# A change to a kernel

A Trainium2 kernel in Tile. Each change is traced through the code before it is run; then its result is given, and at the end why.

## The inputs

From the reference program:

~~~python
D_MODEL = 1024
BATCH = 1
SEQ = 512
DEPTH = 1
SB_HEADS = 8
SB_HEAD_DIM = 64
SB_WIDTH = SB_HEADS * SB_HEAD_DIM
SB_BLOCK = 128
GLA_HEADS = 4
GLA_DK = 64
GLA_DV = 128
GLA_KW = GLA_HEADS * GLA_DK
GLA_VW = GLA_HEADS * GLA_DV
GLA_RANK = 16
GLA_TAU = 16.0
GLA_CHUNK = 64
D_FF = 2816
CONV_WIDTH = 3
EPS = 1e-6
IN_SIZES = (SB_WIDTH, SB_WIDTH, SB_WIDTH,
            GLA_KW, GLA_KW, GLA_VW, GLA_VW,
            GLA_RANK,
            D_MODEL, D_MODEL)
IN_TOTAL = sum(IN_SIZES)
DEPTH_2 = 2
GRID_W = 64
POOL_WINDOWS = (2, 4, 8, 16)
N_POOL_GROUPS = 4
POOL_GROUP_DIM = D_MODEL // 8
POOL_DIM = N_POOL_GROUPS * POOL_GROUP_DIM
ATT_HEADS = 8
ATT_KV_HEADS = 2
ATT_HEAD_DIM = D_MODEL // 16
ATT_Q_DIM = ATT_HEADS * ATT_HEAD_DIM
ATT_KV_DIM = ATT_KV_HEADS * ATT_HEAD_DIM
Q_BLOCK = 128
ROPE_THETA = 10000.0
EVEN_IN_DIM = POOL_DIM + ATT_Q_DIM + 2 * ATT_KV_DIM
EVEN_MIX_DIM = POOL_DIM + ATT_Q_DIM
MLSTM_HEADS = 8
MLSTM_QK_DIM = D_MODEL // 16
N_GATES = 4 * MLSTM_HEADS
def setup_inputs(seed=0):
    out = dict(first_inputs(seed))
    for name, value in second_inputs(seed + 1).items():
        if name != "x":
            out[name + "_2"] = value
    return out
def setup_inputs(seed=0):
    import zlib
    import numpy as np
    out = dict(_drawn_inputs(seed))
    spreads = {}
    factors = {'norm_mix_g': 2.862,
     'b_gate': 8.0,
     'b_alpha': 3.321,
     'gla_norm_g': 7.572,
     'norm_ffn_g': 3.556,
     'conv_b': 8.0,
     'ev_b_pool_2': 5.955,
     'ev_q_gain_2': 8.0,
     'ev_k_gain_2': 8.0,
     'od_conv_b_2': 24.249}
    for name, (base, spread) in spreads.items():
        noise = np.random.default_rng([zlib.crc32(name.encode()), seed]).standard_normal(out[name].shape)
        drawn = base * np.exp(spread * noise) if base else spread * noise
        out[name] = __import__('jax').numpy.asarray(drawn.astype(out[name].dtype))
    for name, factor in factors.items():
        out[name] = (out[name] * factor).astype(out[name].dtype)
    return out
~~~

## The kernel

This version passes the check below. Parts that the changes do not touch are left out, as marked.

~~~python
from contextlib import ExitStack
import numpy as np
import concourse.bass as bass
import concourse.tile as tile
from concourse import mybir
from concourse._compat import with_exitstack
F32 = mybir.dt.float32
F32R = mybir.dt.float32r
U32 = mybir.dt.uint32
AF = mybir.ActivationFunctionType
ALU = mybir.AluOpType
AX = mybir.AxisListType
P = 128
D = 1024
T = 512
KC = D // P
TB = T // P
FF = 2816
NF = FF // P
EPS = 1e-6
# ... lines 21 to 26 stand in the diff
def _k_major(units, key, src, layer, cols, kc=KC):
    for k in range(0, kc, 2):
        units.append(((key, k // 2), src, layer, [(kk * P, cols) for kk in (k, k + 1)]))
def _columns(units, key, src, layer, cols, kc=KC):
    units.append((key, src, layer, [(k * P, cols) for k in range(kc)]))
def _ffn_units(units, name, a, g, o):
    for half, (i0, i1) in enumerate(HALVES):
        for i in range(i0, i1):
            if half == 0 and i < 2:
                if i == 0:
                    for k in range(0, KC, 2):
# ... lines 38 to 42 left out
                        units.append(((name, "first", k // 2), None, None, bl))
                continue
# ... lines 45 to 51 stand in the diff
    u = []
# ... lines 53 to 63 stand in the diff
    for n in range(KC):
        for j in range(2):
# ... lines 66 to 80 left out
    for n in range(KC):
        c = _r(n * P, n * P + P)
        bl = [(k * P, c) for k in range(4)]
        for g in range(4):
            bl.append((np.concatenate([512 + 64 * h + _r(0, 64) for h in (g, 4 + g)]), c))
# ... lines 86 to 92 stand in the diff
    _k_major(u, ("ov", 1), "od_w_in_2", 0, _r(1536, 2048))
    for p in range(4):
# ... lines 95 to 102 left out
PLAN = plan()
def _blocks(unit):
    key, src, layer, bl = unit
    for b in bl:
        yield b if len(b) == 4 else (b[0], b[1], src, layer)
WIDTHS = [sum(len(b[1]) for b in _blocks(u)) for u in PLAN]
# ... lines 109 to 111 left out
    for unit, off, width in zip(PLAN, OFFS, WIDTHS):
        v = tape[off * P:(off + width) * P].reshape(P, width)
        c0 = 0
# ... lines 115 to 134 left out
    for name, (c0, c) in PCOL.items():
# ... lines 136 to 153 left out
    rot = np.zeros((P, P))
# ... lines 155 to 166 left out
        lo, hi = np.clip(t - w // 2, 0, T), np.clip(t + w - w // 2, 0, T)
        ic.append(np.tile((1.0 / (hi - lo))[None, :], (P, 1)))
    c["icount"] = np.concatenate(ic, 1)
    scan = np.ones((P, T))
# ... lines 171 to 173 left out
def chunk_mask():
    i = np.arange(P)
    m = (i[:, None] <= i[None, :]) & (i[:, None] // 64 == i[None, :] // 64)
    return np.tile(m.astype(np.uint32), (1, 4))
CONST = constants()
COFF, _n = {}, 0
# ... lines 180 to 190 stand in the diff
            i = self.n_raw
            w = WIDTHS[i]
# ... lines 193 to 197 left out
    def split(self, upto):
        while self.n_split < min(upto, len(PLAN)):
# ... lines 200 to 211 stand in the diff
        assert PLAN[i][0] == key, (PLAN[i][0], key)
# ... lines 213 to 227 stand in the diff
            psum.pop("stack").close()
            psum.clear()
        st = ExitStack()
# ... lines 231 to 245 stand in the diff
        c0 = PCOL[name][0] + i
        return pt[rows, c0:c0 + n]
    def const_tile(pool, name, rows=P, tag=None):
        c0, w = COFF[name]
# ... lines 250 to 256 stand in the diff
    V.memset(epst, EPS)
    def rounded(pool, src, name):
        t = pool.tile(list(src.shape), F32R, name=f"r_{name}", tag=f"r_{name}")
        V.tensor_copy(out=t, in_=src)
        return t
    W = Stream(nc, tape, raw_p, spl_p)
    W.load(4)
    xh = [pers.tile([P, T], F32R, name=f"xh{c}") for c in range(KC)]
    xl = [pers.tile([P, T], F32R, name=f"xl{c}") for c in range(KC)]
    mod = [pers.tile([P, 48], F32, name=f"mod{l}") for l in range(2)]
    mraw = [pers.tile([P, 48], F32, name=f"mraw{l}") for l in range(2)]
    def mm3(ps, w, x, start, stop):
# ... lines 269 to 279 stand in the diff
    def split_ps(src, hi, lo, scale=1.0):
        A.activation(out=hi, in_=src, func=AF.Copy, scale=scale)
        if scale == 1.0:
            V.tensor_tensor(out=lo, in0=src, in1=hi.bitcast(F32), op=ALU.subtract)
        else:
            V.scalar_tensor_tensor(out=lo, in0=src, scalar=scale, in1=hi.bitcast(F32), op0=ALU.mult, op1=ALU.subtract)
    def rms_scale(ps, name):
        r = tmp.tile([P, T], F32, name=name, tag="rstd")
        A.activation(out=r, in_=ps, func=AF.Ln, bias=epst[:, 0:1])
        A.activation(out=r, in_=r, func=AF.Exp, scale=-0.5)
# ... lines 290 to 292 left out
    def sigmoid_sb(out, in_):
        A.activation(out=out, in_=in_, func=AF.Exp, scale=-1.0)
        A.activation(out=out, in_=out, func=AF.Ln, bias=1.0)
# ... lines 296 to 371 stand in the diff
        cbt = pool.tile([P, D], F32, name="cbt", tag="adaw", bufs=3)
        nc.scalar.dma_start(out=cbt, in_=cb)
        A.activation(out=scb, in_=cbt, func=AF.Silu)
        return scb
    def ada_steps(n, pool, scb):
        for _ in range(min(n, len(ada_q))):
# ... lines 378 to 382 left out
            if j == 47:
                V.tensor_tensor(out=mod[l], in0=mraw[l], in1=pc("ada_b_2", 48 * l, 48), op=ALU.add)
# ... lines 385 to 391 stand in the diff
            scb = condition(pool) if ada_q else None
            gh = [big.tile([P, T], F32R, name=f"gh{i}") for i in range(11)]
            gl = [big.tile([P, T], F32R, name=f"gl{i}") for i in range(11)]
            for half, (i0, i1) in enumerate(HALVES):
# ... lines 396 to 402 stand in the diff
                        project(pa, W.get((name, "a", i)))
                        project(pg, W.get((name, "g", i)))
# ... lines 405 to 430 stand in the diff
    for c in range(4, 8):
        oh[c], ol[c] = osp.tile([P, T], F32R, name=f"oh{c}"), osp.tile([P, T], F32R, name=f"ol{c}")
    gla = mixc.enter_context(ExitStack())
# ... lines 434 to 458 stand in the diff
        V.tensor_scalar(out=a, in0=ps, scalar1=pc("b_alpha", c), scalar2=None, op0=ALU.add)
        V.tensor_scalar(out=e, in0=a, scalar1=-80.0, scalar2=None, op0=ALU.max)
        A.activation(out=e, in_=e, func=AF.Exp, scale=-1.0)
        A.activation(out=e, in_=e, func=AF.Ln, bias=1.0)
        V.scalar_tensor_tensor(out=a, in0=e, scalar=-1.0, in1=a, op0=ALU.mult, op1=ALU.min)
        cum = g2.tile([P, T], F32, name="cum", tag="g_t2")
        V.tensor_tensor_scan(out=cum, data0=scanm, data1=a, initial=0.0, op0=ALU.mult, op1=ALU.add)
# ... lines 466 to 468 left out
        A.activation(out=eq, in_=cum, func=AF.Exp, scale=1.0 / 16.0)
        A.activation(out=ei, in_=cum, func=AF.Exp, scale=-1.0 / 16.0)
        c3 = cum.rearrange("p (n c) -> p n c", c=64)
        V.tensor_tensor(out=ee.rearrange("p (n c) -> p n c", c=64), in0=c3[:, :, 63:64].to_broadcast([P, 8, 64]),
                        in1=c3, op=ALU.subtract)
        A.activation(out=ee, in_=ee, func=AF.Exp, scale=1.0 / 16.0)
# ... lines 475 to 480 stand in the diff
        project(ps, W.get(("gq", c)))
        t = gE[c][0]
        V.scalar_tensor_tensor(out=t, in0=ps, scalar=0.125, in1=gE[c][0], op0=ALU.mult, op1=ALU.mult)
        gq.append(t)
    for c in range(2):
        ps = bank("ps_gk")
        project(ps, W.get(("gk", c)))
        t = gE[c][1]
        V.tensor_tensor(out=t, in0=ps, in1=gE[c][1], op=ALU.mult)
        gki.append(t)
# ... lines 491 to 510 stand in the diff
            return dss[n % 2][rows, (n // 2) * P:(n // 2 + 1) * P]
# ... lines 512 to 517 left out
        for n in range(7):
            if n == 0:
                V.tensor_copy(out=st[:, 1, :], in_=ds(n))
            else:
                V.scalar_tensor_tensor(out=st[:, n + 1, :], in0=st[:, n, :], scalar=gE[c][3][:, n:n + 1], in1=ds(n),
                                       op0=ALU.mult, op1=ALU.add)
# ... lines 524 to 530 stand in the diff
            am = attm[hd % 2]
            V.copy_predicated(out=am, mask=cmk, data=at)
            po = bank("ps_go", "g")
            for b in range(TB):
                s = slice(b * P, b * P + P)
                PE.matmul(po[:, s], gv[b][:, hd * P:(hd + 1) * P], am[:, s], start=True, stop=False)
                for n in (2 * b, 2 * b + 1):
                    q = slice(64 * n, 64 * n + 64)
# ... lines 539 to 556 stand in the diff
    rc = {}
    for k in ("negtri", "negones", "strict"):
        rc[k] = rounded(sp1, const_tile(sp1, k), k)
    rc["ident"] = rounded(sp1, cn["ident"], "ident")
# ... lines 561 to 573 stand in the diff
            z = [bank("ps_z", "z") for _ in range(3)]
# ... lines 575 to 606 left out
            for j in range(4):
                o, t0 = SBJ[j]
# ... lines 609 to 618 stand in the diff
    yh = [bp.tile([P, T], F32R, name=f"yh{c}") for c in range(KC)]
    yl = [bp.tile([P, T], F32R, name=f"yl{c}") for c in range(KC)]
    for n in range(KC):
# ... lines 622 to 628 left out
        u = W.get(("br", n))
# ... lines 630 to 649 stand in the diff
        V.scalar_tensor_tensor(out=c[:, 1:], in0=pa[:, :T - 1], scalar=pc("conv_w", 22 + i), in1=c[:, 1:],
                               op0=ALU.mult, op1=ALU.add)
        V.scalar_tensor_tensor(out=c[:, 2:], in0=pa[:, :T - 2], scalar=pc("conv_w", i), in1=c[:, 2:],
                               op0=ALU.mult, op1=ALU.add)
# ... lines 654 to 683 stand in the diff
    ropes = ev.enter_context(ExitStack())
    ep = ropes.enter_context(tc.tile_pool(name="ep", bufs=1, side="right"))
# ... lines 686 to 692 stand in the diff
        A.activation(out=t[:, PAD:T + PAD], in_=ps, func=AF.Copy)
# ... lines 694 to 709 stand in the diff
        split_sb(t, hi, lo)
    table("natural_log_exp_and_others")
    ekh, ekl = e1.tile([P, T], F32R, name="ekh"), e1.tile([P, T], F32R, name="ekl")
    ps = bank("ps_ek")
# ... lines 714 to 718 left out
    ps = bank("ps_ev")
# ... lines 720 to 726 stand in the diff
        for kv in range(2):
# ... lines 728 to 732 left out
        ps = bank("ps_eq")
# ... lines 734 to 736 left out
    for g, w in enumerate(POOL_W):
# ... lines 738 to 747 left out
        V.tensor_tensor(out=t, in0=cur[:, o:o + T], in1=icount[:, g * T:(g + 1) * T], op=ALU.mult)
        V.tensor_tensor(out=t, in0=t, in1=ups[g][:, PAD:PAD + T], op=ALU.subtract)
# ... lines 750 to 762 stand in the diff
    for g in range(4):
        po = bank("ps_eo", "o")
        for kv in range(2):
# ... lines 766 to 784 left out
                    PE.transpose(pt_ps[:, tb * P:(tb + 1) * P], ptile[tb][:, sb * P:(sb + 1) * P], cn["ident"])
                split_ps(pt_ps, pth[sb], ptl[sb])
            for sb in range(TB):
                mm3(po, (evh[sb][:, kv, :], evl[sb][:, kv, :]), (pth[sb], ptl[sb]),
# ... lines 789 to 802 stand in the diff
    def up1(pool, i, pa, pg, gh, gl):
        c = pool.tile([P, T], F32, name="cv", tag="cv")
# ... lines 805 to 824 stand in the diff
            for i in range(4):
# ... lines 826 to 840 stand in the diff
                        op0=ALU.add)
        V.tensor_scalar(out=ge, in0=gf, scalar1=-80.0, scalar2=None, op0=ALU.max)
        A.activation(out=ge, in_=ge, func=AF.Exp, scale=-1.0)
        A.activation(out=ge, in_=ge, func=AF.Ln, bias=1.0)
        V.scalar_tensor_tensor(out=gf, in0=ge, scalar=-1.0, in1=gf, op0=ALU.mult, op1=ALU.min)
# ... lines 846 to 855 left out
        V.tensor_tensor(out=gi, in0=gi, in1=cums, op=ALU.subtract)
# ... lines 857 to 859 left out
        V.scalar_tensor_tensor(out=cums, in0=cums, scalar=-1.0, in1=mx, op0=ALU.mult, op1=ALU.subtract)
        V.tensor_scalar(out=mx, in0=mx, scalar1=-1.0, scalar2=None, op0=ALU.mult)
# ... lines 862 to 866 left out
        for tb in range(TB):
# ... lines 868 to 873 left out
        ones = o1.tile([P, P], F32R, name="ones")
# ... lines 875 to 881 stand in the diff
            PE.matmul(ps, sel[:R, j:j + 1].to_broadcast([R, P]), gr_[nm][i], start=(i == 0), stop=(i == 1))
# ... lines 883 to 885 left out
    outs = {}
# ... lines 887 to 893 stand in the diff
                return pc("od_conv_w_2", 8 * i + c)
# ... lines 895 to 904 left out
            hi, lo = o2.tile([P, T], F32R, name=what + "h", tag=what + "h"), o2.tile([P, T], F32R, name=what + "l", tag=what + "l")
            split_sb(t, hi, lo)
            qk.append((hi, lo))
        (qh, ql), (kh, kl) = qk
# ... lines 909 to 917 stand in the diff
                mb = spread("m", 32 * d + hd)
# ... lines 919 to 936 left out
            for d in range(2):
# ... lines 938 to 955 left out
                hs.append(em)
# ... lines 957 to 963 stand in the diff
                                   op0=ALU.mult, op1=ALU.mult)
# ... lines 965 to 983 stand in the diff
        "xT": np.ascontiguousarray(inp["x"][0].T.reshape(KC, P, T)),
# ... lines 985 to 1007 left out
~~~

## The check

Each version is built for the chip and then run in the instruction-level simulator with its race detector on. The run must end, and the outputs must be finite and agree with the reference within bounds. A version can fail by a data race, a semaphore race, a deadlock, NaN or inf, wrong values, a read of memory that it has not written, or a refusal by the build. The simulator fills memory that was never written with NaN and refuses most reads of bytes that still belong to an earlier tile. Tile gives a tile its slot at its first write; tiles of one tag take their slots in the order in which the code first writes them, while other ready work may be reordered; a deadlock over slots is found when the kernel is built.

## Change 1, to the kernel above

~~~diff
--- before.py
+++ after.py
@@ -21,6 +21,8 @@
 NEG = -1e30
 POOL_W = (2, 4, 8, 16)
 HALVES = ((0, 11), (11, 22))
+ALL = slice(0, T)
+HV = (slice(0, T // 2), slice(T // 2, T))
 DEINT = np.concatenate([np.arange(0, 64, 2), np.arange(1, 64, 2)])
 def _r(a, b):
     return np.arange(a, b)
@@ -45,7 +47,7 @@
             for what, (s, l, c) in (("a", a), ("g", g)):
                 _columns(units, (name, what, i), s, l, _r(c + i * P, c + i * P + P))
         for n in range(KC):
-            for part, (f0, f1) in enumerate(((i0, i0 + 6), (i0 + 6, i1))):
+            for part, (f0, f1) in enumerate(((i0, i0 + 8), (i0 + 8, i1))):
                 units.append(((name, "o", half, n, part), o[0], o[1],
                               [(f * P, _r(n * P, n * P + P)) for f in range(f0, f1)]))
 def plan():
@@ -53,11 +55,11 @@
     _k_major(u, "gr", "w_in", 0, _r(2560, 3072))
     _k_major(u, "gv", "w_in", 0, _r(2048, 2560))
     _columns(u, "ga", "w_in", 0, _r(3072, 3088))
+    _k_major(u, "sv", "w_in", 0, _r(1024, 1536))
     for i in range(2):
         _columns(u, ("gq", i), "w_in", 0, _r(1536 + i * P, 1664 + i * P))
     for i in range(2):
         _columns(u, ("gk", i), "w_in", 0, _r(1792 + i * P, 1920 + i * P))
-    _k_major(u, "sv", "w_in", 0, _r(1024, 1536))
     for i in range(4):
         _columns(u, ("sq", i), "w_in", 0, _r(i * P, i * P + P))
         _columns(u, ("sk", i), "w_in", 0, _r(512 + i * P, 640 + i * P))
@@ -86,7 +88,7 @@
         u.append((("eo", n), "ev_w_out_2", 0, bl))
     _ffn_units(u, "f1", ("ffn_w1_2", 0, 0), ("ffn_w3_2", 0, 0), ("ffn_w2_2", 0))
     _k_major(u, ("ov", 0), "od_w_in_2", 0, _r(1024, 1536))
-    gc = -np.ones(104, int)
+    gc = -np.ones(P, int)
     for h in range(8):
         gc[h], gc[32 + h], gc[64 + h], gc[96 + h] = 3072 + h, 3072 + 16 + h, 3072 + 8 + h, 3072 + 24 + h
     _columns(u, "og", "od_w_in_2", 0, gc)
@@ -180,11 +182,18 @@
 for _name, _a in CONST.items():
     COFF[_name] = (_n, _a.shape[1])
     _n += _a.shape[1]
+class Weights:
+    def __init__(self, parts):
+        self.parts = parts
+    def __call__(self, c0, w=P):
+        hi, lo = self.parts[c0 // 512]
+        c0 %= 512
+        return hi[:, c0:c0 + w], lo[:, c0:c0 + w]
 class Stream:
     def __init__(self, nc, tape, raw, split, ahead=(4, 2)):
         self.nc, self.tape, self.raw_pool, self.pool = nc, tape, raw, split
         self.ahead = ahead
-        self.raws, self.parts = {}, {}
+        self.raws, self.units = {}, {}
         self.n_raw = self.n_split = self.n = 0
     def load(self, upto):
         while self.n_raw < min(upto, len(PLAN)):
@@ -200,12 +209,15 @@
             i = self.n_split
             self.load(i + 1)
             raw = self.raws.pop(i)
-            w = WIDTHS[i]
-            hi = self.pool.tile([P, w], F32R, name="whi", tag="whi")
-            lo = self.pool.tile([P, w], F32R, name="wlo", tag="wlo")
-            self.nc.scalar.activation(out=hi, in_=raw, func=AF.Copy)
-            self.nc.vector.tensor_tensor(out=lo, in0=raw, in1=hi.bitcast(F32), op=ALU.subtract)
-            self.parts[i] = (hi, lo)
+            parts = []
+            for c0 in range(0, WIDTHS[i], 512):
+                w = min(512, WIDTHS[i] - c0)
+                hi = self.pool.tile([P, w], F32R, name="whi", tag="whi")
+                lo = self.pool.tile([P, w], F32R, name="wlo", tag="wlo")
+                self.nc.scalar.activation(out=hi, in_=raw[:, c0:c0 + w], func=AF.Copy)
+                self.nc.vector.tensor_tensor(out=lo, in0=raw[:, c0:c0 + w], in1=hi.bitcast(F32), op=ALU.subtract)
+                parts.append((hi, lo))
+            self.units[i] = Weights(parts)
             self.n_split += 1
     def get(self, key):
         i = self.n
@@ -213,15 +225,16 @@
         self.load(i + self.ahead[0])
         self.split(i + self.ahead[1])
         self.n += 1
-        return self.parts.pop(i)
+        return self.units.pop(i)
 @with_exitstack
 def tile_two_blocks(ctx, tc, tape, xT, par, ada, cb, w_up, const, cmask, out, stop=None):
     nc = tc.nc
     V, A, G, PE = nc.vector, nc.scalar, nc.gpsimd, nc.tensor
     pers = ctx.enter_context(tc.tile_pool(name="pers", bufs=1))
     raw_p = ctx.enter_context(tc.tile_pool(name="raw", bufs=3))
-    spl_p = ctx.enter_context(tc.tile_pool(name="spl", bufs=3))
+    spl_p = ctx.enter_context(tc.tile_pool(name="spl", bufs=8))
     tmp = ctx.enter_context(tc.tile_pool(name="tmp", bufs=2))
+    psr = ctx.enter_context(tc.tile_pool(name="psr", bufs=2, space=bass.MemoryType.PSUM))
     psum = {}
     def banks(**kinds):
         if psum:
@@ -231,15 +244,17 @@
         psum["stack"] = st
         psum["pool"] = st.enter_context(tc.tile_pool(name="ps", bufs=1, space=bass.MemoryType.PSUM))
         psum["kinds"] = kinds
-        assert sum(kinds.values()) <= 8
+        assert sum(kinds.values()) <= 6
     def bank(name, kind="p"):
-        kind = kind if kind in psum["kinds"] else "p"
+        if kind == "r":
+            return psr.tile([P, T], F32, name=name, tag="r")
         return psum["pool"].tile([P, T], F32, name=name, tag=kind, bufs=psum["kinds"][kind])
     ctx.callback(lambda: psum.pop("stack").close())
-    banks(p=4, g=4)
+    banks(p=6)
     h = [pers.tile([P, T], F32, name=f"h{c}") for c in range(KC)]
-    for c in range(KC):
-        nc.gpsimd.dma_start(out=h[c], in_=xT[c])
+    for tk in HV:
+        for c in range(KC):
+            (nc.sync if c % 2 else nc.scalar).dma_start(out=h[c][:, tk], in_=xT[c, :, tk])
     pt = pers.tile([P, NPC], F32, name="pt")
     nc.scalar.dma_start(out=pt, in_=par)
     def pc(name, i=0, n=1, rows=slice(0, P)):
@@ -250,7 +265,7 @@
         t = pool.tile([rows, w], F32, name=f"c_{name}", tag=tag or f"c_{name}")
         nc.scalar.dma_start(out=t, in_=const[:rows, c0:c0 + w])
         return t
-    cn = {k: const_tile(pers, k) for k in ("mean_v", "mean_h", "ident", "rot")}
+    cn = {k: const_tile(pers, k) for k in ("mean_v", "ident")}
     mean1, powers, epst = (pers.tile([P, n], F32, name=k) for k, n in (("mean1", 1), ("powers", TB), ("epst", 1)))
     V.memset(mean1, 1.0 / D)
     V.memset(powers, -0.5)
@@ -269,11 +284,9 @@
         PE.matmul(ps, w[0], x[0], start=start, stop=False)
         PE.matmul(ps, w[0], x[1], start=False, stop=False)
         PE.matmul(ps, w[1], x[0], start=False, stop=stop)
-    def wcol(u, k, w=P, m=P):
-        return u[0][:, k * w:k * w + m], u[1][:, k * w:k * w + m]
-    def project(ps, u, w=P, m=P, n=KC, x=None):
+    def project(ps, u, w=P, n=KC, x=None):
         for k in range(n):
-            mm3(ps, wcol(u, k, w, m), (xh[k], xl[k]) if x is None else x[k], k == 0, k == n - 1)
+            mm3(ps, u(k * w, w), (xh[k], xl[k]) if x is None else x[k], k == 0, k == n - 1)
     def split_sb(src, hi, lo):
         A.activation(out=hi, in_=src, func=AF.Copy)
         V.tensor_tensor(out=lo, in0=src, in1=hi.bitcast(F32), op=ALU.subtract)
@@ -296,76 +309,91 @@
         A.activation(out=out, in_=out, func=AF.Exp, scale=-1.0)
     class SquareSum:
         def __init__(self, g=None):
-            self.g, self.n, self.acc = g, 0, None
-        def add(self, c):
-            if c == 0:
-                if self.g is None:
-                    sq = tmp.tile([P, T], F32, name="sqa", tag="sqa", bufs=1)
-                else:
-                    sq = tmp.tile([P, T], F32, name="sqag", tag="rstd")
+            self.g, self.last = g, {}
+            if g is None:
+                self.acc = tmp.tile([P, T], F32, name="sqa", tag="sqa", bufs=1)
             else:
-                sq = tmp.tile([P, T], F32, name="sq", tag="sq")
-            if self.g is None:
-                A.activation(out=sq, in_=h[c], func=AF.Square)
+                self.acc = tmp.tile([P, T], F32, name="sqag", tag="rstd")
+        def add(self, c, tk=ALL):
+            sq = self.acc if c == 0 else tmp.tile([P, T], F32, name="sq", tag="sq")
+            A.activation(out=sq[:, tk], in_=h[c][:, tk], func=AF.Square,
+                         scale=1.0 if self.g is None else self.g[:, c:c + 1])
+            if c == KC - 1:
+                self.last[tk.start] = sq
+            elif c:
+                V.tensor_tensor(out=self.acc[:, tk], in0=self.acc[:, tk], in1=sq[:, tk], op=ALU.add)
+        def mean(self, ps, c0, tk):
+            n = (tk.stop - tk.start) // P
+            for i in range(n):
+                t = slice(tk.start + i * P, tk.start + i * P + P)
+                PE.matmul(ps[:, c0 + i:c0 + i + 1], self.acc[:, t], mean1, start=True, stop=False)
+                PE.matmul(ps[:, c0 + i:c0 + i + 1], self.last[tk.start][:, t], mean1, start=False, stop=True)
+            m = tmp.tile([P, n], F32, name="msq", tag="msq", bufs=4)
+            V.tensor_scalar(out=m, in0=ps[:, c0:c0 + n], scalar1=EPS, scalar2=None, op0=ALU.add)
+            return m
+        def scale(self, tk):
+            m = self.mean(bank("ps_ms", "r"), 0, tk)
+            G.tensor_tensor(out=m, in0=m, in1=powers[:, :m.shape[1]], op=ALU.pow)
+            ps = bank("ps_rs", "r")
+            spread_tokens(m, ps, 0)
+            return ps
+    def spread_tokens(m, ps, c0):
+        for i in range(m.shape[1]):
+            PE.matmul(ps[:, c0 + i * P:c0 + (i + 1) * P], m[:, i:i + 1].to_broadcast([P, P]), cn["ident"],
+                      start=True, stop=True)
+    def normed(rstd, gain, shift, tk):
+        n = tk.stop - tk.start
+        for c in range(KC):
+            t = tmp.tile([P, T], F32, name="xn", tag="xn")[:, :n]
+            V.scalar_tensor_tensor(out=t, in0=h[c][:, tk], scalar=gain[:, c:c + 1], in1=rstd[:, :n],
+                                   op0=ALU.mult, op1=ALU.mult)
+            if shift is None:
+                split_sb(t, xh[c][:, tk], xl[c][:, tk])
             else:
-                A.activation(out=sq, in_=h[c], func=AF.Square, scale=self.g[:, c:c + 1])
-            if c == 0:
-                self.acc = sq
-            elif c < KC - 1:
-                V.tensor_tensor(out=self.acc, in0=self.acc, in1=sq, op=ALU.add)
-            else:
-                self.last = sq
-        def mean(self, name):
-            ps = bank("ps_ms", "g")
-            for tb in range(TB):
-                t = slice(tb * P, tb * P + P)
-                PE.matmul(ps[:, tb:tb + 1], self.acc[:, t], mean1, start=True, stop=False)
-                PE.matmul(ps[:, tb:tb + 1], self.last[:, t], mean1, start=False, stop=True)
-            m = tmp.tile([P, TB], F32, name=name, tag=name, bufs=1)
-            V.tensor_scalar(out=m, in0=ps[:, :TB], scalar1=EPS, scalar2=None, op0=ALU.add)
-            return m
-        def scale(self):
-            m = self.mean("msq")
-            G.tensor_tensor(out=m, in0=m, in1=powers, op=ALU.pow)
-            return spread_tokens(m)
-    def spread_tokens(m):
-        ps = bank("ps_rs", "g")
-        for tb in range(TB):
-            PE.matmul(ps[:, tb * P:(tb + 1) * P], m[:, tb:tb + 1].to_broadcast([P, P]), cn["ident"],
-                      start=True, stop=True)
-        return ps
-    def normed(rstd, gain, shift=None):
-        for c in range(KC):
-            t = tmp.tile([P, T], F32, name="xn", tag="xn")
-            V.scalar_tensor_tensor(out=t, in0=h[c], scalar=gain[:, c:c + 1], in1=rstd, op0=ALU.mult, op1=ALU.mult)
-            if shift is None:
-                split_sb(t, xh[c], xl[c])
-            else:
-                A.activation(out=xh[c], in_=t, func=AF.Identity, bias=shift[:, c:c + 1])
-                V.scalar_tensor_tensor(out=xl[c], in0=t, scalar=shift[:, c:c + 1], in1=xh[c].bitcast(F32),
-                                       op0=ALU.add, op1=ALU.subtract)
-    def natural(key, sink):
+                A.activation(out=xh[c][:, tk], in_=t, func=AF.Identity, bias=shift[:, c:c + 1])
+                V.scalar_tensor_tensor(out=xl[c][:, tk], in0=t, scalar=shift[:, c:c + 1],
+                                       in1=xh[c][:, tk].bitcast(F32), op0=ALU.add, op1=ALU.subtract)
+    def norm_of(ssum, gain, shift=None):
+        return lambda tk: normed(ssum.scale(tk), gain, shift, tk)
+    def natural(key, sink, norm=None):
+        us = [W.get((key, k2)) for k2 in range(KC // 2)]
         pss = [bank("ps_nat") for _ in range(TB)]
-        for k2 in range(KC // 2):
-            u = W.get((key, k2))
-            for kk in range(2):
-                k = 2 * k2 + kk
-                w = (u[0][:, kk * 512:(kk + 1) * 512], u[1][:, kk * 512:(kk + 1) * 512])
-                for tb in range(TB):
+        for i, tk in enumerate(HV) if norm else ((0, ALL),):
+            if norm:
+                norm(tk)
+            for k in range(KC):
+                for tb in range(tk.start // P, tk.stop // P):
                     s = slice(tb * P, tb * P + P)
-                    mm3(pss[tb], (xh[k][:, s], xl[k][:, s]), w, k == 0, k == KC - 1)
+                    mm3(pss[tb], (xh[k][:, s], xl[k][:, s]), us[k // 2]((k % 2) * 512, 512), k == 0, k == KC - 1)
         for tb in range(TB):
             sink(tb, pss[tb])
-    def k_first(get, n=4):
-        pss = [bank("ps_kf") for _ in range(n)]
-        for k2 in range(KC // 2):
-            u = get(k2)
-            for kk in range(2):
-                k = 2 * k2 + kk
-                for j in range(n):
-                    c = kk * 512 + j * P
-                    mm3(pss[j], (u[0][:, c:c + P], u[1][:, c:c + P]), (xh[k], xl[k]), k == 0, k == KC - 1)
+    def k_first(get, norm):
+        us = [get(k2) for k2 in range(KC // 2)]
+        pss = [bank("ps_kf") for _ in range(4)]
+        for tk in HV:
+            norm(tk)
+            for k in range(KC):
+                for j in range(4):
+                    mm3(pss[j][:, tk], us[k // 2]((k % 2) * 512 + j * P), (xh[k][:, tk], xl[k][:, tk]),
+                        k == 0, k == KC - 1)
         return pss
+    def out_product(unit, nb, xs, add, after, by_halves=True):
+        def run(ps, ws, tk):
+            for b in range(nb):
+                mm3(ps, ws[b], (xs[b][0][:, tk], xs[b][1][:, tk]), b == 0, b == nb - 1)
+        n_all = KC - 2 if by_halves else KC
+        for n in range(n_all):
+            ps = bank("ps_o")
+            run(ps, unit(n), ALL)
+            add(n, ps, ALL)
+            after(n, ALL)
+        wss = {n: unit(n) for n in range(n_all, KC)}
+        for tk in HV:
+            for n, ws in wss.items():
+                ps = bank("ps_o")[:, :T // 2]
+                run(ps, ws, tk)
+                add(n, ps, tk)
+                after(n, tk)
     ada_q = [(l, j) for l in range(2) for j in range(48)]
     def condition(pool):
         scb = pool.tile([P, D], F32, name="scb", tag="scb", bufs=1)
@@ -385,7 +413,7 @@
                 for s in (8, 32):
                     V.tensor_scalar(out=mod[l][:, s:s + 8], in0=mod[l][:, s:s + 8], scalar1=1.0, scalar2=None,
                                     op0=ALU.add)
-    def ffn(name, first, up, gated, after):
+    def ffn(name, norm, up, add, after):
         with ExitStack() as c2:
             pool = c2.enter_context(tc.tile_pool(name=f"{name}p", bufs=2))
             big = c2.enter_context(tc.tile_pool(name=f"{name}g", bufs=1))
@@ -396,7 +424,7 @@
                 for i in range(i0, i1):
                     if half == 0 and i < 2:
                         if i == 0:
-                            four = k_first(lambda k2: W.get((name, "first", k2)))
+                            four = k_first(lambda k2: W.get((name, "first", k2)), norm)
                         pa, pg = four[2 * i], four[2 * i + 1]
                     else:
                         pa, pg = bank("ps_a"), bank("ps_g")
@@ -405,26 +433,19 @@
                     up(pool, i, pa, pg, gh[i - i0], gl[i - i0])
                     if name != "f2":
                         ada_steps(2 if half else 3, pool, scb)
-                for n in range(KC):
-                    ps = bank("ps_o")
-                    f = 0
-                    for part, nb in enumerate((6, 5)):
-                        u = W.get((name, "o", half, n, part))
-                        for b in range(nb):
-                            mm3(ps, wcol(u, b), (gh[f], gl[f]), f == 0, f == 10)
-                            f += 1
-                    gated(n, ps)
-                    if half:
-                        after(n)
-    def add_h(n, ps):
-        V.tensor_tensor(out=h[n], in0=ps, in1=h[n], op=ALU.add)
+                def unit(n):
+                    u = [W.get((name, "o", half, n, part)) for part in range(2)]
+                    return [u[f // 8](f % 8 * P) for f in range(11)]
+                out_product(unit, 11, list(zip(gh, gl)), add, after if half else lambda n, tk: None, by_halves=half == 1)
+    def add_h(n, ps, tk):
+        V.tensor_tensor(out=h[n][:, tk], in0=ps, in1=h[n][:, tk], op=ALU.add)
     def dump():
         for c in range(KC):
             nc.sync.dma_start(out=out[c], in_=h[c])
     ssum = SquareSum()
-    for c in range(KC):
-        ssum.add(c)
-    normed(ssum.scale(), pc("norm_mix_g", 0, 8))
+    for tk in HV:
+        for c in range(KC):
+            ssum.add(c, tk)
     mixc = ctx.enter_context(ExitStack())
     osp = mixc.enter_context(tc.tile_pool(name="osp", bufs=1))
     oh, ol = [None] * 8, [None] * 8
@@ -434,25 +455,25 @@
     gp = gla.enter_context(tc.tile_pool(name="gp", bufs=1))
     g2 = gla.enter_context(tc.tile_pool(name="g2", bufs=2))
     sr = [gp.tile([P, T], F32, name=f"sr{c}") for c in range(4)]
-    for c, ps in enumerate(k_first(lambda k2: W.get(("gr", k2)))):
+    for c, ps in enumerate(k_first(lambda k2: W.get(("gr", k2)), norm_of(ssum, pc("norm_mix_g", 0, 8)))):
         if c == 0:
             table("natural_log_exp_and_others")
         sigmoid_sb(sr[c], ps)
         V.tensor_tensor(out=sr[c], in0=ps, in1=sr[c], op=ALU.mult)
     gv = [gp.tile([P, 512], F32, name=f"gv{tb}") for tb in range(TB)]
     natural("gv", lambda tb, ps: A.activation(out=gv[tb], in_=ps, func=AF.Copy))
-    wup = gp.tile([16, 256], F32, name="wup")
+    wup = tmp.tile([16, 256], F32, name="wup", tag="rstd")
     nc.scalar.dma_start(out=wup, in_=w_up)
-    scanm = const_tile(gp, "scan")
+    scanm = const_tile(tmp, "scan", tag="sq")
     cmk = gp.tile([P, T], U32, name="cmk")
     nc.scalar.dma_start(out=cmk, in_=cmask)
-    ga = gp.tile([16, T], F32, name="ga")
+    ga = tmp.tile([16, T], F32, name="ga", tag="xn")
     ps = bank("ps_ga")
-    project(ps[:16, :], W.get("ga"), w=16, m=16)
+    project(ps[:16, :], W.get("ga"), w=16)
     V.tensor_copy(out=ga, in_=ps[:16, :])
     gE = []
     for c in range(2):
-        ps = bank("ps_al", "g")
+        ps = bank("ps_al", "r")
         PE.matmul(ps, wup[:, c * P:(c + 1) * P], ga, start=True, stop=True)
         a = g2.tile([P, T], F32, name="ga_a", tag="g_t1")
         e = g2.tile([P, T], F32, name="ga_e", tag="g_t2")
@@ -475,6 +496,11 @@
         dec = gp.tile([P, 8], F32, name=f"dec{c}")
         V.tensor_copy(out=dec, in_=eq.rearrange("p (n c) -> p n c", c=64)[:, :, 63])
         gE.append((eq, ei, ee, dec))
+    sbs = mixc.enter_context(ExitStack())
+    sbp = sbs.enter_context(tc.tile_pool(name="sbp", bufs=1, side="right"))
+    svh = [sbp.tile([P, 512], F32R, name=f"svh{tb}") for tb in range(TB)]
+    svl = [sbp.tile([P, 512], F32R, name=f"svl{tb}") for tb in range(TB)]
+    natural("sv", lambda tb, ps: split_ps(ps, svh[tb], svl[tb]))
     gq, gki, gke = [], [], []
     for c in range(2):
         ps = bank("ps_gq")
@@ -491,20 +517,28 @@
         t = gE[c][2]
         V.tensor_tensor(out=t, in0=ps, in1=gE[c][2], op=ALU.mult)
         gke.append(t)
-    sbp = mixc.enter_context(tc.tile_pool(name="sbp", bufs=1, side="right"))
-    svh = [sbp.tile([P, 512], F32R, name=f"svh{tb}") for tb in range(TB)]
-    svl = [sbp.tile([P, 512], F32R, name=f"svl{tb}") for tb in range(TB)]
-    natural("sv", lambda tb, ps: split_ps(ps, svh[tb], svl[tb]))
+    banks(p=2, g=4)
+    sqk = []
+    def stick_qk(pair):
+        t = [sbp.tile([P, T], F32R, name=n, tag=n, bufs=2) for n in ("sqh", "sql", "skh", "skl")]
+        kind = "p" if pair < 2 else "r"
+        ps = bank("ps_sq", kind)
+        project(ps, W.get(("sq", pair)))
+        split_ps(ps, t[0], t[1], 0.125)
+        ps = bank("ps_sk", kind)
+        project(ps, W.get(("sk", pair)))
+        split_ps(ps, t[2], t[3])
+        sqk.append(t)
     attm = [gp.tile([P, T], F32, name=f"attm{i}") for i in range(2)]
     for t in attm:
         G.memset(t, 0.0)
     for c in range(2):
-        kt = bank("ps_kt", "g")
+        kt = bank("ps_kt", "r")
         for b in range(TB):
             PE.transpose(kt[:, b * P:(b + 1) * P], gke[c][:, b * P:(b + 1) * P], cn["ident"])
-        kn = g2.tile([P, T], F32, name="kn", tag="kn")
+        kn = gp.tile([P, T], F32, name="kn", tag="kn")
         A.activation(out=kn, in_=kt, func=AF.Copy)
-        st = gp.tile([P, 8, P], F32, name=f"st{c}")
+        st = gp.tile([P, 8, P], F32, name="st", tag="st")
         G.memset(st[:, 0, :], 0.0)
         dss = [bank("ps_ds", "g") for _ in range(2)]
         def ds(n, rows=slice(0, P)):
@@ -524,7 +558,7 @@
         for hh in range(2):
             hd = 2 * c + hh
             r = slice(64 * hh, 64 * hh + 64)
-            at = bank("ps_at", "g")
+            at = bank("ps_at", "r")
             for b in range(TB):
                 s = slice(b * P, b * P + P)
                 PE.matmul(at[:, s], gki[c][r, s], gq[c][r, s], start=True, stop=True)
@@ -539,18 +573,20 @@
                     PE.matmul(po[:, q], st[r, n, :], gq[c][r, q], start=False, stop=(n % 2 == 1))
             sq = g2.tile([P, T], F32, name="gsq", tag="g_t1")
             A.activation(out=sq, in_=po, func=AF.Square)
-            ms = bank("ps_gm", "g")
+            ms = bank("ps_gm", "r")
             PE.matmul(ms, cn["mean_v"], sq, start=True, stop=True)
             rs = rms_scale(ms, "rs_g")
             t = g2.tile([P, T], F32, name="gout", tag="g_t2")
             V.scalar_tensor_tensor(out=t, in0=po, scalar=pc("gla_norm_g", hd), in1=rs, op0=ALU.mult, op1=ALU.mult)
             V.tensor_tensor(out=t, in0=t, in1=sr[hd], op=ALU.mult)
             split_sb(t, oh[4 + hd], ol[4 + hd])
+    stick_qk(0)
+    stick_qk(1)
     gla.close()
     osp2 = mixc.enter_context(tc.tile_pool(name="osp2", bufs=1))
     for c in range(4):
         oh[c], ol[c] = osp2.tile([P, T], F32R, name=f"oh{c}"), osp2.tile([P, T], F32R, name=f"ol{c}")
-    banks(p=1, z=6, o=1)
+    banks(z=5, o=1)
     stick = mixc.enter_context(ExitStack())
     sp1 = stick.enter_context(tc.tile_pool(name="sp1", bufs=1))
     sp2 = stick.enter_context(tc.tile_pool(name="sp2", bufs=2))
@@ -561,13 +597,7 @@
     SBJ = ((0, 0), (512, 128), (1024, 256), (896, 384))
     BANKS = ((0, 512), (512, 512), (1024, 256))
     for pair in range(4):
-        qh, ql, kh, kl = (sp2.tile([P, T], F32R, name=n, tag=n) for n in ("sqh", "sql", "skh", "skl"))
-        ps = bank("ps_sq")
-        project(ps, W.get(("sq", pair)))
-        split_ps(ps, qh, ql, 0.125)
-        ps = bank("ps_sk")
-        project(ps, W.get(("sk", pair)))
-        split_ps(ps, kh, kl)
+        qh, ql, kh, kl = sqk[pair]
         for hh in range(2):
             hd = 2 * pair + hh
             r = slice(64 * hh, 64 * hh + 64)
@@ -609,10 +639,13 @@
                 w = T - t0
                 c = slice(hd * 64, hd * 64 + 64)
                 mm3(po[:64, t0:], (svh[j][:, c], svl[j][:, c]), (ph[:, o:o + w], pl[:, o:o + w]), j == 0, j == 3)
+            if hh == 0 and pair < 2:
+                stick_qk(pair + 2)
             A.activation(out=oh[pair][r, :], in_=po[:64, :], func=AF.Copy)
             V.tensor_tensor(out=ol[pair][r, :], in0=po[:64, :], in1=oh[pair][r, :].bitcast(F32), op=ALU.subtract)
     stick.close()
-    banks(p=8)
+    sbs.close()
+    banks(p=6)
     brc = mixc.enter_context(ExitStack())
     bp = brc.enter_context(tc.tile_pool(name="bp", bufs=1))
     b2 = brc.enter_context(tc.tile_pool(name="b2", bufs=2))
@@ -630,20 +663,20 @@
         for j in range(2):
             ps = bank("ps_br")
             for k in range(4):
-                mm3(ps, wcol(u, 4 * j + k), (oh[4 * j + k], ol[4 * j + k]), k == 0, k == 3)
+                mm3(ps, u((4 * j + k) * P), (oh[4 * j + k], ol[4 * j + k]), k == 0, k == 3)
             V.tensor_tensor(out=sig[j], in0=ps, in1=sig[j], op=ALU.mult)
         G.tensor_tensor(out=sig[0], in0=sig[0], in1=sig[1], op=ALU.add)
         split_sb(sig[0], yh[n], yl[n])
     ssum = SquareSum()
-    for n in range(KC):
-        ps = bank("ps_wo")
-        project(ps, W.get(("wo", n)), x=list(zip(yh, yl)))
-        add_h(n, ps)
-        ssum.add(n)
+    def blocks(key):
+        def unit(n):
+            u = W.get((key, n))
+            return [u(b * P) for b in range(KC)]
+        return unit
+    out_product(blocks("wo"), KC, list(zip(yh, yl)), add_h, ssum.add)
     mixc.close()
     if stop == "mix":
         return dump()
-    normed(ssum.scale(), pc("norm_ffn_g", 0, 8))
     def up0(pool, i, pa, pg, gh, gl):
         c = pool.tile([P, T], F32, name="cv", tag="cv")
         A.activation(out=c, in_=pa, func=AF.Identity, scale=pc("conv_w", 44 + i), bias=pc("conv_b", i))
@@ -654,30 +687,43 @@
         A.activation(out=c, in_=c, func=AF.Gelu_apprx_tanh)
         V.tensor_tensor(out=c, in0=pg, in1=c, op=ALU.mult)
         split_sb(c, gh, gl)
+    norm1 = norm_of(ssum, pc("norm_ffn_g", 0, 8))
     s1, s2 = SquareSum(), SquareSum(pc("norm_final_g", 0, 8))
-    def after0(n):
-        s1.add(n)
-        s2.add(n)
-    ffn("f0", True, up0, add_h, after0)
-    m1, m2 = s1.mean("msq"), s2.mean("msq2")
-    G.tensor_tensor(out=m1, in0=m1, in1=powers, op=ALU.pow)
-    t = tmp.tile([P, TB], F32, name="r1sq", tag="r1sq", bufs=1)
-    V.tensor_tensor(out=t, in0=m1, in1=m1, op=ALU.mult)
-    V.tensor_scalar(out=m2, in0=m2, scalar1=-EPS, scalar2=None, op0=ALU.add)
-    V.tensor_tensor(out=m2, in0=m2, in1=t, op=ALU.mult)
-    V.tensor_scalar(out=m2, in0=m2, scalar1=EPS, scalar2=None, op0=ALU.add)
-    G.tensor_tensor(out=m2, in0=m2, in1=powers, op=ALU.pow)
-    r1 = spread_tokens(m1)
-    for c in range(KC):
-        V.scalar_tensor_tensor(out=h[c], in0=h[c], scalar=pc("norm_final_g", c), in1=r1, op0=ALU.mult, op1=ALU.mult)
+    def after0(n, tk):
+        s1.add(n, tk)
+        s2.add(n, tk)
+    ffn("f0", norm1, up0, add_h, after0)
+    gfs = pers.tile([P, 8], F32, name="gfs")
+    V.tensor_tensor(out=gfs, in0=mod[0][:, 8:16], in1=pc("norm_final_g", 0, 8), op=ALU.mult)
+    def norm2(tk):
+        ps = bank("ps_ms", "r")
+        m1, m2 = s1.mean(ps, 0, tk), s2.mean(ps, 8, tk)
+        pw = powers[:, :m1.shape[1]]
+        G.tensor_tensor(out=m1, in0=m1, in1=pw, op=ALU.pow)
+        t = tmp.tile([P, 2], F32, name="r1sq", tag="r1sq")
+        V.tensor_tensor(out=t, in0=m1, in1=m1, op=ALU.mult)
+        V.tensor_scalar(out=m2, in0=m2, scalar1=-EPS, scalar2=None, op0=ALU.add)
+        V.tensor_tensor(out=m2, in0=m2, in1=t, op=ALU.mult)
+        V.tensor_scalar(out=m2, in0=m2, scalar1=EPS, scalar2=None, op0=ALU.add)
+        G.tensor_tensor(out=m2, in0=m2, in1=pw, op=ALU.pow)
+        V.tensor_tensor(out=m2, in0=m2, in1=m1, op=ALU.mult)
+        ps = bank("ps_rs", "r")
+        spread_tokens(m2, ps, 0)
+        spread_tokens(m1, ps, 256)
+        normed(ps, gfs, mod[0][:, 0:8], tk)
+        for c in range(KC):
+            V.scalar_tensor_tensor(out=h[c][:, tk], in0=h[c][:, tk], scalar=pc("norm_final_g", c), in1=ps[:, 256:],
+                                   op0=ALU.mult, op1=ALU.mult)
     if stop == "first":
+        for tk in HV:
+            norm2(tk)
         return dump()
-    normed(spread_tokens(m2), mod[0][:, 8:16], mod[0][:, 0:8])
     def gated_add(g):
-        def f(n, ps):
-            V.scalar_tensor_tensor(out=h[n], in0=ps, scalar=g[:, n:n + 1], in1=h[n], op0=ALU.mult, op1=ALU.add)
+        def f(n, ps, tk):
+            V.scalar_tensor_tensor(out=h[n][:, tk], in0=ps, scalar=g[:, n:n + 1], in1=h[n][:, tk],
+                                   op0=ALU.mult, op1=ALU.add)
         return f
-    banks(p=4, r=4)
+    banks(p=4, q=2)
     ev = ctx.enter_context(ExitStack())
     e1 = ev.enter_context(tc.tile_pool(name="e1", bufs=1))
     e2 = ev.enter_context(tc.tile_pool(name="e2", bufs=2))
@@ -686,7 +732,7 @@
     ep2 = ropes.enter_context(tc.tile_pool(name="ep2", bufs=2, side="right"))
     PAD = 8
     ups = []
-    for g, ps in enumerate(k_first(lambda k2: W.get(("pu", k2)))):
+    for g, ps in enumerate(k_first(lambda k2: W.get(("pu", k2)), norm2)):
         t = ep.tile([P, T + 2 * PAD], F32, name=f"up{g}")
         G.memset(t[:, :PAD], 0.0)
         G.memset(t[:, T + PAD:], 0.0)
@@ -694,16 +740,17 @@
         ups.append(t)
     cos, sin = const_tile(ep, "cos"), const_tile(ep, "sin")
     icount = const_tile(ep, "icount")
+    mean_h, rot = const_tile(ep, "mean_h"), const_tile(ep, "rot")
     def rope(ps, gain, hi, lo):
         sq = ep2.tile([P, T], F32, name="rsq", tag="rsq")
         A.activation(out=sq, in_=ps, func=AF.Square)
-        ms = bank("ps_rm", "r")
-        PE.matmul(ms, cn["mean_h"], sq, start=True, stop=True)
+        ms = bank("ps_rm", "q")
+        PE.matmul(ms, mean_h, sq, start=True, stop=True)
         rs = rms_scale(ms, "rs_q")
         t = ep2.tile([P, T], F32, name="rqg", tag="rqg")
         V.scalar_tensor_tensor(out=t, in0=ps, scalar=gain, in1=rs, op0=ALU.mult, op1=ALU.mult)
-        pr = bank("ps_rr", "r")
-        PE.matmul(pr, cn["rot"], t, start=True, stop=True)
+        pr = bank("ps_rr", "q")
+        PE.matmul(pr, rot, t, start=True, stop=True)
         V.tensor_tensor(out=sq, in0=pr, in1=sin, op=ALU.mult)
         G.tensor_tensor(out=t, in0=t, in1=cos, op=ALU.mult)
         V.tensor_tensor(out=t, in0=t, in1=sq, op=ALU.add)
@@ -720,7 +767,7 @@
     for tb in range(TB):
         s = slice(tb * P, tb * P + P)
         for k in range(KC):
-            mm3(ps[:, s], (xh[k][:, s], xl[k][:, s]), wcol(u, k), k == 0, k == KC - 1)
+            mm3(ps[:, s], (xh[k][:, s], xl[k][:, s]), u(k * P), k == 0, k == KC - 1)
     for tb in range(TB):
         G.memset(evh[tb].bitcast(F32), 0.0)
         G.memset(evl[tb].bitcast(F32), 0.0)
@@ -750,13 +797,13 @@
         th, tl = ep2.tile([P, T], F32R, name="pldh", tag="pldh"), ep2.tile([P, T], F32R, name="pldl", tag="pldl")
         split_sb(t, th, tl)
         ps = bank("ps_wp")
-        mm3(ps, wcol(u, g), (th, tl), True, True)
+        mm3(ps, u(g * P), (th, tl), True, True)
         t = ep2.tile([P, T], F32, name="pld", tag="pld")
         V.tensor_scalar(out=t, in0=ps, scalar1=pc("ev_b_pool_2", g), scalar2=pc("ev_pool_scale_2", g),
                         op0=ALU.add, op1=ALU.mult)
         split_sb(t, xh[g], xl[g])
     ropes.close()
-    banks(s=3, t=3, o=2)
+    banks(s=2, t=2, o=2)
     at = ev.enter_context(ExitStack())
     a2 = at.enter_context(tc.tile_pool(name="a2", bufs=2))
     a3 = at.enter_context(tc.tile_pool(name="a3", bufs=3))
@@ -789,14 +836,9 @@
                     kv == 0 and sb == 0, kv == 1 and sb == TB - 1)
         split_ps(po, xh[4 + g], xl[4 + g])
     at.close()
-    banks(p=8)
+    banks(p=6)
     ssum = SquareSum()
-    add = gated_add(mod[0][:, 16:24])
-    for n in range(KC):
-        ps = bank("ps_ew")
-        project(ps, W.get(("eo", n)))
-        add(n, ps)
-        ssum.add(n)
+    out_product(blocks("eo"), KC, list(zip(xh, xl)), gated_add(mod[0][:, 16:24]), ssum.add)
     ev.close()
     if stop == "even":
         return dump()
@@ -805,20 +847,19 @@
         A.activation(out=c, in_=pa, func=AF.Silu)
         V.tensor_tensor(out=c, in0=pg, in1=c, op=ALU.mult)
         split_sb(c, gh, gl)
-    normed(ssum.scale(), mod[0][:, 32:40], mod[0][:, 24:32])
+    norm3 = norm_of(ssum, mod[0][:, 32:40], mod[0][:, 24:32])
     ssum = SquareSum()
-    ffn("f1", True, up1, gated_add(mod[0][:, 40:48]), ssum.add)
+    ffn("f1", norm3, up1, gated_add(mod[0][:, 40:48]), ssum.add)
     if stop == "evenffn":
         return dump()
-    normed(ssum.scale(), mod[1][:, 8:16], mod[1][:, 0:8])
-    banks(p=5, g=3)
+    banks(p=4, g=2)
     od = ctx.enter_context(ExitStack())
     o1 = od.enter_context(tc.tile_pool(name="o1", bufs=1))
     heads = od.enter_context(tc.tile_pool(name="heads", bufs=1))
     def by_head(n):
         return [heads.tile([P, T], F32R, name=f"{n}{p}", tag=f"head{n}{p}") for p in "hl"]
     ov = [None] * 8
-    def values(half):
+    def values(half, norm=None):
         for i in range(4):
             ov[4 * half + i] = by_head(4 * half + i)
         def sink(tb, ps):
@@ -826,15 +867,15 @@
                 hi, lo = ov[4 * half + i]
                 s = slice(tb * P, tb * P + P)
                 split_ps(ps[:, i * P:(i + 1) * P], hi[:, s], lo[:, s])
-        natural(("ov", half), sink)
-    values(0)
+        natural(("ov", half), sink, norm)
+    values(0, norm_of(ssum, mod[1][:, 8:16], mod[1][:, 0:8]))
     table("natural_log_exp_and_others")
     gr_ = {}
     with ExitStack() as gs:
         gpool = gs.enter_context(tc.tile_pool(name="gpool", bufs=1))
         R = 40
         ps = bank("ps_og", "g")
-        project(ps[:104, :], W.get("og"), w=104, m=104)
+        project(ps, W.get("og"))
         gi, gf, ge = (gpool.tile([R, T], F32, name=n) for n in ("gi", "gf", "ge"))
         V.tensor_scalar(out=gi, in0=ps[0:R, :], scalar1=pc("od_gate_b_2", rows=slice(0, R)), scalar2=None, op0=ALU.add)
         V.tensor_scalar(out=gf, in0=ps[64:64 + R, :], scalar1=pc("od_gate_b_2", rows=slice(64, 64 + R)), scalar2=None,
@@ -875,7 +916,7 @@
         V.tensor_copy(out=ones, in_=onef)
     o2 = od.enter_context(tc.tile_pool(name="o2", bufs=2))
     values(1)
-    banks(p=1, s=2, b=2, n=3)
+    banks(s=2, b=1, n=3)
     def spread(nm, j):
         ps = bank("ps_sp", "b")
         for i in range(2):
@@ -887,7 +928,7 @@
     for pair in range(4):
         qk = []
         for what, c in (("oq", pair), ("ok", 4 + pair)):
-            ps = bank("ps_oqk")
+            ps = bank("ps_oqk", "r")
             project(ps, W.get((what, pair)))
             t = o2.tile([P, T], F32, name="ocv", tag="ocv")
             def tap(i):
@@ -909,9 +950,9 @@
         for hh in range(2):
             hd = 2 * pair + hh
             r = slice(64 * hh, 64 * hh + 64)
-            ps = bank("ps_oo")
+            ps = bank("ps_oo", "r")
             project(ps, W.get(("oo", hd)))
-            so = o2.tile([P, T], F32, name="so", tag="so")
+            so = o2.tile([P, T], F32, name="so", tag="so", bufs=1)
             sigmoid_sb(so, ps)
             E = []
             for d in range(2):
@@ -957,7 +998,7 @@
             G.tensor_tensor(out=hs[0], in0=hs[0], in1=hs[1], op=ALU.add)
             sq = tmp.tile([P, T], F32, name="osq", tag="sq")
             A.activation(out=sq, in_=hs[0], func=AF.Square)
-            ms = bank("ps_om", "n")
+            ms = bank("ps_om", "b")
             PE.matmul(ms, cn["mean_v"], sq, start=True, stop=True)
             rs = rms_scale(ms, "rs_o")
             V.scalar_tensor_tensor(out=sq, in0=hs[0], scalar=pc("od_head_gain_2", hd), in1=rs,
@@ -965,19 +1006,14 @@
             V.tensor_tensor(out=sq, in0=sq, in1=so, op=ALU.mult)
             outs[hd] = by_head(hd)
             split_sb(sq, *outs[hd])
-    banks(p=8)
+    banks(p=6)
     ssum = SquareSum()
-    add = gated_add(mod[1][:, 16:24])
-    for n in range(KC):
-        ps = bank("ps_ow")
-        project(ps, W.get(("ow", n)), x=outs)
-        add(n, ps)
-        ssum.add(n)
+    out_product(blocks("ow"), KC, outs, gated_add(mod[1][:, 16:24]), ssum.add)
     od.close()
     if stop == "odd":
         return dump()
-    normed(ssum.scale(), mod[1][:, 32:40], mod[1][:, 24:32])
-    ffn("f2", True, up1, gated_add(mod[1][:, 40:48]), lambda n: nc.sync.dma_start(out=out[n], in_=h[n]))
+    ffn("f2", norm_of(ssum, mod[1][:, 32:40], mod[1][:, 24:32]), up1, gated_add(mod[1][:, 40:48]),
+        lambda n, tk: nc.sync.dma_start(out=out[n, :, tk], in_=h[n][:, tk]))
 def layouts(inp):
     return {
         "tape": pack_tape(inp),
~~~

### Trace

1. The diff, in order.
- `ALL` and `HV` are added. FFN output units go from 6+5 to 8+3 blocks. "sv" moves before "gq". `gc` widens to 128.
- `Weights` and `split` cut each unit into 512-wide `whi`/`wlo` tiles, and `spl` goes from 3 to 8 bufs.
- Pool `psr` (tag r, 2 banks) is new; the remaining PSUM kinds total at most 6. The `h` loads go by halves.
- `mean_h` and `rot` move to `ep`. `wcol` goes.
- `SquareSum`, `mean`, `normed`, `natural`, `k_first` and `out_product` work on token halves.
- GLA: `wup`, `scan` and `ga` borrow tmp tags; `st` and `kn` have one slot; `sbp` opens earlier; `stick_qk` gets two slots per tag.
- `norm2` with `gfs`, the bank kinds, `so` with one slot, and the stores by `tk`.

2. Weight indexing. A 1024-wide unit gives parts 0 and 1; `self.parts[c0 // 512]` with `c0 %= 512` sends k=0 to part 0 column 0, k=3 to 384, k=4 to part 1 column 0, k=7 to 384. In `k_first`, k=7, j=3 gives 512+384=896, part 1 column 384. FFN: f=0 is u[0](0), f=7 is u[0](896), f=8 is u[1](0), f=10 is u[1](256) in a part 384 wide. For half 1, 11+8=19 leaves blocks 19, 20, 21. "ga" is one part of 128, k=7 at 112. All stay inside bytes that `split` wrote.

3. Do eight slots suffice? `k_first` holds four units for both halves: 4 × 2 = 8 tiles per tag, exactly eight. The fourth `get` also splits one unit ahead, whose first write waits for unit 0. Unit 0's readers need `xh`/`xl` and the four `pss` banks, none of which depends on that later split. Other ready work may pass the waiting split, so there is no cycle. `out_product` holds 2 × (2+1) = 6 FFN tiles, or 2 × 2 = 4 for "wo".

4. Plan order. `get` asserts the key. Code asks gr, gv, ga, sv, gq, gk, then sq/sk for pairs 0 and 1, later 2 and 3. The plan is gr, gv, ga, sv, gq, gk, then alternating sq/sk. These match. FFN by halves fetches n=6 and n=7 in order before the half loop.

5. Square sums. In the initial pass c=7 stores `last[0]`; half 1 cycles in the other of the two "sq" slots and ends in `last[256]`. Two held, two slots. Then "scan" takes tag sq after the mean matmuls release one.

6. Does f0 need four held "sq" tiles against two slots? `after0(7, HV[0])` leaves s1.last[0] and s2.last[0], filling both. `s1.add(6, HV[1])` then needs a slot. The slots come back through `norm2(HV[0])`, whose matmuls read `self.acc[:, t]` with t in 0..255 and `last[0]`. The pending writes touch `acc[:, 256:512]`, disjoint columns. The mean needs an r bank, free here, and `msq`, four bufs. The `ps_kf` and weight slots come before it in text but are not its inputs. Ready work may be reordered, so those matmuls run and release both slots, after which half 1 proceeds. The same happens on `norm2(HV[1])`. No cycle on region-level dependencies; whole-tile tracking would make one. This is the tightest place.

7. PSUM accumulation. `k_first` puts both halves of `pss[j]` in one bank. The Trainium skill's PSUM page says `first_mm` clears bits over the bank and not data. Half 0 ends at k=7 before half 1's start at k=0, and no later accumulation returns to half 0, so its sums stay. In `mean`, each column's pair start/stop is consecutive. In `norm2`, s1 uses columns 0..1 and s2 8..9; `spread_tokens` uses 0..255 and 256..511, each 2 × 128.

8. Bank counts: 6+2, 2+4+2, 5+1+2, 4+2+2 (even and odd), 2+2+2+2, 2+1+3+2: none exceeds 8. Kinds asked in printed lines exist in each phase: ps_oqk and ps_oo use r after p vanishes. The z users in lines 575 to 606 are left out; the three `ps_z` fit five.

9. `stick_qk(2)` is issued in pair 0, hh=0, while pair 0's tiles are still needed for hh=1. Its splits wait for release; it holds two r banks meanwhile. Printed lines for hh=1 use z and o, so hh=1 finishes and the tiles turn over. Pair 3 follows pair 1 in the same way.

10. `st` with one slot: c=1's memset and state updates wait for c=0's `po` matmuls, which do not need c=1. `dss` takes two g banks and `po` one of the rest. `kn` likewise.

11. GLA space in bytes, from printed tiles. pers: 24×2048 + about 3000 = 52152; raw 12288; spl 8×2×2048 = 32768; tmp 4096×3 + 2048 + about 200 = 14536; osp 16384. Sum 128128. gp: sr 8192, gv 8192, cmk 2048, eq/ei/ee 12288, dec 64, attm 4096, kn 2048, st 4096 = 41024. g2 8192. sbp 16384+16384 = 32768. Total 210112 against about 212,800, about 2.7 KB free. Unprinted tiles could matter but cannot be counted.

12. Values. `norm2` forms m1 = rstd1 and m2 = rstd2·rstd1; `gfs` is gain2·norm_final_g, so h·gfs·m2 equals the second norm of the first's output. `normed` reads h before the in-place update of the same half. `gfs` is written before its use. `norm_of(ssum, ...)` binds the old object before `ssum = SquareSum()`. og's extra columns hold code -1 as the gaps in the old 104 did, and rows 104 to 127 are not read.

13. Operands. GpSimd touches only `m` and `powers` in SBUF. `normed` has one PSUM input, `rstd`; the h update also has one. Matmul outputs of 256 or 512 fp32 fit a bank. The `out` stores read `h[n][:, tk]` after the add of the same region.

14. Weighing: the riskiest new access is the "sq" slot in `s1.add(6, HV[1])`, closed by `mean` reading only `acc[:, t]` of half 0; second is the 2.7 KB space margin. Nothing printed reaches a failure, so a pass is forecast, with a slot deadlock as the main alternative.

Verdict before the run: it passes the check (chance of passing: 66 in 100).

### Result

The version passed the check.

## Why change 1 passed

A near version failed with a data race:

~~~text
RaceCondition: Single-core race (core 0)
READ(sq_178) without proper synchronization with prior op WRITE(sq_157) which is Activation instruction #23, but this READ is only synchronized with Activation instructions through #21.
Prior Instruction I-158 : ACT Activation wait:S[DVE_49]>=9 out=[dt.float32@sq_157_set:[[512, 128], [1, 256]]] in=[dt.float32@h7_80_set:[[512, 128], [1, 256]], 0, 1, 0] func=ActivationFunctionType.Square  update:S[Activation_49]++1
[cut]
~~~

From that version to this one:

~~~diff
--- before.py
+++ after.py
@@ -310,5 +310,5 @@
     class SquareSum:
         def __init__(self, g=None):
-            self.g = g
+            self.g, self.last = g, {}
             if g is None:
                 self.acc = tmp.tile([P, T], F32, name="sqa", tag="sqa", bufs=1)
@@ -320,5 +320,5 @@
                          scale=1.0 if self.g is None else self.g[:, c:c + 1])
             if c == KC - 1:
-                self.last = sq
+                self.last[tk.start] = sq
             elif c:
                 V.tensor_tensor(out=self.acc[:, tk], in0=self.acc[:, tk], in1=sq[:, tk], op=ALU.add)
@@ -328,5 +328,5 @@
                 t = slice(tk.start + i * P, tk.start + i * P + P)
                 PE.matmul(ps[:, c0 + i:c0 + i + 1], self.acc[:, t], mean1, start=True, stop=False)
-                PE.matmul(ps[:, c0 + i:c0 + i + 1], self.last[:, t], mean1, start=False, stop=True)
+                PE.matmul(ps[:, c0 + i:c0 + i + 1], self.last[tk.start][:, t], mean1, start=False, stop=True)
             m = tmp.tile([P, n], F32, name="msq", tag="msq", bufs=4)
             V.tensor_scalar(out=m, in0=ps[:, c0:c0 + n], scalar1=EPS, scalar2=None, op0=ALU.add)
~~~

The easiest place to break is `SquareSum` once it works by halves. In the code, the first pass runs `for tk in HV: for c in range(KC): ssum.add(c, tk)`, so both halves come before the first `mean` in code order. With c = 7 each half leaves a separate `sq` tile with only its own 256 columns written. `self.last[tk.start] = sq` keeps both, and `mean` reads `self.last[tk.start][:, t]`, so columns 0 to 255 come from the half-0 tile and 256 to 511 from the half-1 tile.

The near version had `self.last = sq`. The second half replaced the reference, so `mean` for the first half read columns that the half-1 tile never wrote, and the half-0 tile had no reader. Its slot could then be released and reused.

The message fits: `READ(sq_178)` meets `WRITE(sq_157)`, a Square of `h7` over 256 columns, known only through Activation #21 while that write is #23. Likely `sq_178` is the half-1 tile in the slot of `sq_157`; the part of the message shown, which is cut, prints no address or reader instruction. The deciding rule comes from code and message together: a dependency follows the tile named in the read, so a read of another tile's bytes gets no wait on their writer.

The trace in hindsight. The forecast was right. Step 6 came nearest: it kept `last[0]` per half and asked about two `sq` slots against held tiles. No step asked whether the tile read for half 0 is the tile written for it, so the real risk was only assumed closed in steps 5 and 6.

Step 13 is false as written: "GpSimd touches only `m` and `powers`" holds for the compute lines that the diff adds (there `m`, `m1`, `m2` and `powers`), but in the kernel it also runs `G.memset(t, 0.0)`, `G.tensor_tensor(out=sig[0], ...)` and others, on SBUF tiles.

Step 11 rests on unprinted values (`NPC`, the pool of `eq`, `ei`, `ee`); its sum, 210112, recounts correctly. Step 6 rests on the scheduler passing the waiting write, and step 9 on left-out lines. The pass settles that the build found room and no slot deadlock; it settles nothing about the chip.

To carry over. When an accumulator over whole tiles is changed to run by halves before either half is consumed, check for each held tile reference that every consumer reads the tile its own half wrote, not one a later half has put under the same name.
